# A change to a kernel

A Trainium2 kernel in Tile. Each change is traced through the code before it is run; then its result is given, and at the end why.

## The inputs

From the reference program:

~~~python
D_MODEL = 1024
BATCH = 1
SEQ = 1024
DEPTH = 1
DEC_BATCH = 8
DEC_SEQ = 4
PAST_LEN = 4096
PAGE_SIZE = 128
GDN_HEADS = 8
GDN_DK = 64
GDN_DV = 64
GDN_CONV = 4
GDN_CHUNK = 64
GDN_QK_DIM = GDN_HEADS * GDN_DK
GDN_V_DIM = GDN_HEADS * GDN_DV
GDN_CONV_DIM = 2 * GDN_QK_DIM + GDN_V_DIM
MLA_HEADS = 8
MLA_NOPE = 64
MLA_ROPE = 32
MLA_V = 64
MLA_KV_RANK = 128
MLA_Q_DIM = MLA_HEADS * (MLA_NOPE + MLA_ROPE)
ROPE_THETA = 10000.0
ATTN_Q_BLOCK = 128
MIX_WIDTH = GDN_V_DIM + MLA_HEADS * MLA_V
IN_SPLITS = (GDN_CONV_DIM, GDN_V_DIM, GDN_HEADS, GDN_HEADS, MLA_Q_DIM, MLA_KV_RANK, MLA_ROPE)
IN_DIM = sum(IN_SPLITS)
D_FF = 2816
N_MOD = 9
NORM_EPS = 1e-6
kernel_name = "hybrid_gdn_mla_macaron_adaln_step"
~~~

The reference program's inputs, by name, type and shape:

~~~text
x_prompt: float32 [1, 1024, 1024]
x_sample: float32 [8, 4, 1024]
cache_ckv: float32 [1, 320, 128, 128]
cache_krope: float32 [1, 320, 128, 32]
state_conv: float32 [1, 8, 3, 1536]
state_gdn: float32 [1, 8, 8, 64, 64]
page_table: int32 [8, 32]
c_prompt: float32 [1, 1024]
c_sample: float32 [8, 1024]
ada_w: float32 [1, 1024, 9216]
ada_b: float32 [1, 9216]
norm_ffn1: float32 [1, 1024]
ffn1_wi: float32 [1, 1024, 5632]
ffn1_wo: float32 [1, 2816, 1024]
norm_mix: float32 [1, 1024]
w_in: float32 [1, 1024, 2992]
gdn_conv_w: float32 [1, 4, 1536]
gdn_a_log: float32 [1, 8]
gdn_dt_bias: float32 [1, 8]
gdn_norm: float32 [1, 64]
mla_qn_norm: float32 [1, 64]
mla_qr_norm: float32 [1, 32]
mla_ckv_norm: float32 [1, 128]
mla_kr_norm: float32 [1, 32]
mla_kn_norm: float32 [1, 64]
mla_w_uk: float32 [1, 128, 8, 64]
mla_w_uv: float32 [1, 128, 8, 64]
w_out: float32 [1, 1024, 1024]
norm_ffn2: float32 [1, 1024]
ffn2_wi: float32 [1, 1024, 5632]
ffn2_wo: float32 [1, 2816, 1024]
~~~

## The kernel

This version passes the check below. Parts that the changes do not touch are left out, as marked.

~~~python
from contextlib import ExitStack
import numpy as np
import concourse.bass as bass
import concourse.tile as tile
from concourse import mybir
F32 = mybir.dt.float32
F32R = mybir.dt.float32r
I32 = mybir.dt.int32
AF = mybir.ActivationFunctionType
ALU = mybir.AluOpType
AX = mybir.AxisListType
PSUM = bass.MemoryType.PSUM
DRAM = bass.MemoryType.DRAM
P = 128
D = 1024
KT = D // P
NP = 1024
NSEQ = 8
NQ = 4
NS = NSEQ * NQ
NT = NP + NS
NB = 3
BW = NT // NB
NTL = 9
NMOD = 9
NROW = 1 + NSEQ
EPS = 1e-6
H = 8
PAST = 4096
CH = 2
# ... lines 31 to 37 stand in the diff
WMOD = (3, 1)
POT = ("BC", "B")
FLAG = (2, 2)
HLAG = (4, 2)
# ... lines 42 to 48 stand in the diff
MW = ("Pool",)
MX = ("Pool",)
MY = ("Pool",)
PACE = (1.85, 8.0)
def f(ap):
    return ap.bitcast(F32)
class Banks:
    def __init__(self, **pools):
        self.pools = pools
    def tile(self, shape, dtype, tag, name):
        return self.pools[tag].tile(shape, dtype, tag=tag, name=name)
class Kernel:
    def __init__(self, tc, ins, outs, dbg=None):
        self.tc, self.nc, self.i, self.o = tc, tc.nc, ins, outs
# ... lines 63 to 69 stand in the diff
        nc = self.nc
        hi = self.wsp.tile([P, *shape], F32R, tag="w", name="whi", bufs=self.wbufs)
        lo = self.wsp.tile([P, *shape], F32R, tag="w", name="wlo", bufs=self.wbufs)
        nc.scalar.copy(hi, raw)
        self.wcount += 1
        eng = nc.vector if self.wcount % WMOD[0] in WMOD[1:] else nc.gpsimd
        eng.tensor_tensor(out=lo, in0=raw, in1=f(hi), op=ALU.subtract)
        return hi, lo
    def load_cols(self, w, c0, n):
        raw = self.wraw.tile([P, KT, P], F32, tag="wraw", name="wraw")
        self.nc.sync.dma_start(out=raw[:, :, :n], in_=w[:, c0:c0 + n].rearrange("(k p) c -> p k c", p=P))
        return raw
    def load_rows(self, w, r0):
        raw = self.wraw.tile([P, D], F32, tag="wraw", name="wraw")
        self.nc.sync.dma_start(out=raw, in_=w[r0:r0 + P, :])
        return raw
    def mm3(self, out, whi, wlo, ahi, alo, first, last):
        nc = self.nc
        nc.tensor.matmul(out, whi, ahi, start=first, stop=False)
        nc.tensor.matmul(out, whi, alo, start=False, stop=False)
        nc.tensor.matmul(out, wlo, ahi, start=False, stop=last)
    def setup(self):
        nc, i = self.nc, self.i
        self.const = c = self.pool("const", bufs=1)
        self.ident = c.tile([P, P], F32, name="ident")
        nc.sync.dma_start(out=self.ident, in_=i["k_ident"])
        self.ones = c.tile([P, 1], F32, name="ones")
        nc.vector.memset(self.ones, 1.0)
        self.modT = c.tile([P, NMOD, KT, NROW], F32, name="modT")
        self.vecs = c.tile([P, P], F32, name="vecs")
        self.cT = c.tile([P, KT, 32], F32, name="cT")
        self.hp = self.pool("h", bufs=1)
        self.wbufs = WBUFS
    def weights(self):
        e = ExitStack()
        self.wraw = e.enter_context(self.tc.tile_pool(reuse_waits="tile", name="wraw", bufs=3))
        self.wsp = e.enter_context(self.tc.tile_pool(reuse_waits="tile", name="wsp", bufs=1))
        return e
    def residents(self):
        e = ExitStack()
# ... lines 110 to 117 stand in the diff
            b = at // BW
            m = min((b + 1) * BW, c0 + n) - at
            out.append((b, at - b * BW, m, at - c0))
            at += m
# ... lines 122 to 130 left out
    def rows_of(self, prompt, sample, p, t0, n):
        return prompt[0, t0:t0 + n, :] if p else sample.rearrange("s q d -> (s q) d")
# ... lines 133 to 135 left out
        for b, cb, n, parts in self.tok_tiles():
# ... lines 137 to 144 left out
                pt = ps.tile([P, 4, P], F32, tag="A", name="pt")
# ... lines 146 to 148 left out
    def small_vectors(self, tp, ps, tag):
        nc, i = self.nc, self.i
        rows = tp.tile([P, P], F32, tag="rows", name="rows")
# ... lines 152 to 155 left out
        pt = ps.tile([P, 4, P], F32, tag=tag, name="pt")
        nc.tensor.transpose(pt[:, 0, :], rows, self.ident)
        nc.vector.tensor_copy(self.vecs, pt[:, 0, :])
        crow = tp.tile([32, D], F32, tag="crow", name="crow")
        nc.vector.memset(crow, 0.0)
# ... lines 161 to 166 stand in the diff
        nc.vector.tensor_copy(self.cT, pt)
    def ada(self, m0, nm, tp, ps, tag, bufs=0):
        nc = self.nc
        w = self.i["ada_w"][0]
        acc = ps.tile([P, 512], F32, tag=tag, name="ada")
# ... lines 172 to 175 left out
                       else self.wraw.tile([P, 2, 512], F32, tag="wraw", name="adaw"))
# ... lines 177 to 184 left out
        pt = ps.tile([P, 4, 4, 32], F32, tag=tag, name="adaT")
        for q in range(4):
            nc.tensor.transpose(pt[:, q, :2 * nm, :].rearrange("p j r -> p (j r)"), row[:np_, q * P:(q + 1) * P], self.ident[:np_, :np_])
        bias = self.vecs[:, 0:72].rearrange("p (m k) -> p m k", k=KT)
# ... lines 189 to 195 left out
    def mod_finish(self, m):
        nc = self.nc
        v = self.modT[:, m]
        if m in (2, 8):
            nc.vector.tensor_scalar(v, v, 0.5, None, ALU.mult)
        elif m % 3 == 1:
# ... lines 202 to 259 stand in the diff
        n = BW if b < NB - 1 else BW - NS
        nc.vector.scalar_tensor_tensor(out=x[:, d, :n], in0=ps[:, :n], scalar=self.modT[:, m, d, 0:1], in1=x[:, d, :n],
                                       op0=ALU.mult, op1=ALU.add)
        if n < BW:
            t = tp.tile([P, NS], F32, tag="rt", name="rt", bufs=2)
# ... lines 265 to 282 stand in the diff
                        hook(3.5)
                s = tp.tile([P, BW], F32, tag="fs", name="fs", bufs=2)
                nc.scalar.activation(s, pg[:, 0, :BW], AF.Silu)
                a = tp.tile([P, BW], F32, tag="fa", name="fa", bufs=2)
                nc.vector.tensor_tensor(out=a, in0=s, in1=pg[:, 1, :BW], op=ALU.mult)
# ... lines 288 to 296 stand in the diff
                for d in range(KT):
                    po = ps.tile([P, 512], F32, tag=banks[d % len(banks)], name="po")
                    for n, (ff, act) in enumerate(chunk):
                        self.mm3(po[:, :BW], ws[n][0][:, d * P:(d + 1) * P], ws[n][1][:, d * P:(d + 1) * P],
# ... lines 301 to 333 stand in the diff
        npool = i["cache_ckv"].shape[1]
        self.ccv = i["cache_ckv"][0].rearrange("n (r t) c -> (n r) (t c)", t=8)
# ... lines 336 to 342 left out
        sel = tp.tile([8, P], F32, tag="rows", name="psel")
# ... lines 344 to 353 left out
        raw = tmp([P, 512], "sraw")
        nc.scalar.dma_start(out=raw, in_=src)
        hi = pool.tile([P, 512], F32R, name=name + "h")
        lo = pool.tile([P, 512], F32R, name=name + "l")
# ... lines 358 to 363 left out
    def proj_weights(self, eng=None):
# ... lines 365 to 368 left out
        raw = self.wraw.tile([P, KT, P], F32, tag="wraw", name="wraw")
        at = 0
# ... lines 371 to 373 left out
        hi = self.wsp.tile([P, KT, P], F32R, tag="w", name="whi", bufs=self.wbufs)
        lo = self.wsp.tile([P, KT, P], F32R, tag="w", name="wlo", bufs=self.wbufs)
        nc.scalar.copy(hi[:, :, :m], raw[:, :, :m])
        (eng or nc.gpsimd).tensor_tensor(out=lo[:, :, :m], in0=raw[:, :, :m], in1=f(hi[:, :, :m]), op=ALU.subtract)
        return hi, lo, m
    def proj(self, evac, ps, post=None):
        self.waiting.append((evac, post))
# ... lines 381 to 385 left out
        for b in range(NB):
            for (evac, post), (hi, lo, m) in zip(self.waiting, self.wready):
                pp = ps.tile([P, 512], F32, tag="A", name="pp")
# ... lines 389 to 396 left out
        self.waiting = []
# ... lines 398 to 408 left out
        for t0, n, sz in ((0, 4, P), (4, 4, P), (8, 1, NS)):
            pt = ps.tile([P, 4, P], F32, tag="B", name="ptk")
# ... lines 411 to 414 left out
    def rsqrt(self, y, v, t):
        nc = self.nc
        nc.vector.tensor_scalar(y.bitcast(I32), v.bitcast(I32), -0.5, float(0x5f3759df), ALU.mult, ALU.add)
        for _ in range(3):
            nc.vector.tensor_tensor(out=t, in0=y, in1=y, op=ALU.mult)
            nc.vector.scalar_tensor_tensor(out=t, in0=t, scalar=-0.5, in1=v, op0=ALU.mult, op1=ALU.mult)
            nc.vector.scalar_tensor_tensor(out=y, in0=t, scalar=1.5, in1=y, op0=ALU.add, op1=ALU.mult)
    def pow_rs(self, out, ss, n, scale, tp, post=None, bufs=2):
# ... lines 423 to 428 left out
    def bcast_load(self, pool, src, n, name):
        t = pool.tile([P, n], F32, name=name)
        self.nc.scalar.dma_start(out=t, in_=src.rearrange("(o n) -> o n", o=1).to_broadcast([P, n]))
        return t
# ... lines 433 to 445 stand in the diff
            nc.tensor.transpose(pt[:, m * 24:(m + 1) * 24], st[:, m * P:(m + 1) * P], self.ident[:24, :24])
        nc.vector.tensor_copy(self.stT, pt[:, 0:288].rearrange("p (m r) -> p m r", r=24))
        self.ncv = mp.tile([P, 12, 27], F32, name="ncv")
        self.zero3 = mp.tile([P, 3], F32, name="zero3")
# ... lines 450 to 456 stand in the diff
        for cp in range(2):
# ... lines 458 to 472 stand in the diff
        tb = mp.tile([P, NTL, 48], F32, name="tb")
# ... lines 474 to 479 left out
        sh = [P, NTL, H]
# ... lines 481 to 484 left out
        nc.scalar.activation(e, braw, AF.Exp, scale=-1.0)
# ... lines 486 to 492 left out
        s, s2, pz = tmp("gs"), tmp("gs2"), tmp("gp")
# ... lines 494 to 496 left out
        nc.vector.tensor_tensor(out=s2, in0=s, in1=s, op=ALU.mult)
        nc.vector.tensor_scalar(pz, s2, 2.0 / 17, 2.0 / 15, ALU.mult, ALU.add)
        for d in (13, 11, 9, 7, 5, 3, 1):
            nc.vector.tensor_tensor(out=pz, in0=pz, in1=s2, op=ALU.mult)
            nc.vector.tensor_scalar(pz, pz, 2.0 / d, None, ALU.add)
# ... lines 502 to 511 stand in the diff
        nc.tensor.matmul(pg[:, 1, :], self.k_ball, gp, start=True, stop=True)
        for cp in range(2):
            nc.tensor.matmul(pg[:, 2 + cp, :], self.cpsel[:, cp, :], gp, start=True, stop=True)
        self.gc = mp.tile([P, 8, H], F32, name="gc")
# ... lines 516 to 527 left out
        for hp in range(2):
# ... lines 529 to 531 left out
        pb = ps.tile([P, 512], F32, tag="B", name="pb")
# ... lines 533 to 544 left out
        sh = [P, 8, 2, 64]
# ... lines 546 to 554 left out
            pd = ps.tile([P, 512], F32, tag="B", name="pd")
# ... lines 556 to 570 left out
        W = NP + 3 + 7 * NSEQ
        raw = self.r(tp, [P, W], "raw")
# ... lines 573 to 581 left out
        W = NP + 3 + 7 * NSEQ
# ... lines 583 to 600 left out
        ss = tp.tile([P, NTL * 2], F32, tag="tss", name="tss", bufs=2)
# ... lines 602 to 624 left out
            pt = ps.tile([P, 512], F32, tag="B", name="pch")
# ... lines 626 to 631 left out
            pk = ps.tile([P, 8, 64], F32, tag="B", name="pk")
# ... lines 633 to 661 left out
        yt, y = self.taps(4 + m, raw, tp)
# ... lines 663 to 680 left out
        yt, y = self.taps(m, raw, tp)
# ... lines 682 to 705 left out
        yt, y = self.taps(8 + m, raw, tp)
# ... lines 707 to 718 left out
    def invert(self, tp, rp):
        nc = self.nc
        M = tp.tile([P, 2, 32, 32], F32, name="M")
# ... lines 722 to 752 left out
    def rope(self, r, n, out, tp, t0=0):
        nc = self.nc
        nt = r.shape[1]
        sh = [P, nt, n, 16]
        cs = self.k_rope[:, t0:t0 + nt, 0:16].unsqueeze(2).to_broadcast(sh)
        sn = self.k_rope[:, t0:t0 + nt, 16:32].unsqueeze(2).to_broadcast(sh)
        x1, x2 = r[:, :, :, 0:16], r[:, :, :, 16:32]
        t = [tp.tile(sh, F32, tag=f"rp{k}", name="rp", bufs=1) for k in range(4)]
# ... lines 761 to 768 left out
        nt = v.shape[1]
        ss = tp.tile([P, nt * n], F32, tag="hs", name="hs", bufs=2)
        c = max(1, 512 // (n * d))
        for t0 in range(0, nt, c):
# ... lines 773 to 778 left out
        sh = [P, nt, n, d]
# ... lines 780 to 803 left out
        sq = self.r(rp, [P, H, 96], "mqs")
        nc.scalar.activation(sq, q[:, 0], AF.Square)
        ss = tp.tile([P, 3, 2, H], F32, tag="hs2", name="hs2", bufs=2)
# ... lines 807 to 825 left out
    def mla_c_post(self, row, tp, mp, ps, rp):
# ... lines 827 to 836 left out
        nc.sync.dma_start(out=o["new_ckv_prompt"][0, 0].rearrange("(t p) c -> p t c", p=P), in_=c[:, 0:8, 0, :])
# ... lines 838 to 844 stand in the diff
                nc.tensor.transpose(pt[:, t * P:t * P + sz], c[:sz, t0 + t, 0, :], self.ident[:sz, :sz])
            w = (n - 1) * P + sz
            nc.scalar.copy(self.cTh[:, t0 * P:t0 * P + w], pt[:, :w])
            nc.vector.tensor_tensor(out=self.cTl[:, t0 * P:t0 * P + w], in0=pt[:, :w], in1=f(self.cTh[:, t0 * P:t0 * P + w]), op=ALU.subtract)
# ... lines 849 to 859 left out
        for t in range(NTL):
            yield
            sz = P if t < 8 else NS
            pk = ps.tile([P, 512], F32, tag="B", name="pkn")
            self.mm3(pk[:sz], self.cTh[:, t * P:t * P + sz], self.cTl[:, t * P:t * P + sz], self.wuk[0], self.wuk[1], True, True)
            sq = tp.tile([P, 512], F32, tag="knq", name="knq", bufs=1)
# ... lines 866 to 875 left out
            pv = ps.tile([P, 512], F32, tag="B", name="pv")
# ... lines 877 to 885 left out
    def proj_z(self, m, tp, ps):
        nc = self.nc
        zt = self.r(tp, [P, NT], "zt")
# ... lines 889 to 901 stand in the diff
        order = ORDER.split()
# ... lines 903 to 907 left out
        self.cs = c.tile([NS, P], F32, name="cs")
        self.krs = c.tile([NS, 32], F32, name="krs")
        self.csT = c.tile([P, NS], F32, name="csT")
        self.rsn = c.tile([NS, H], F32, name="rsn")
        with tc.tile_pool(reuse_waits="tile", name="pswa", bufs=4, space=PSUM) as pa, tc.tile_pool(reuse_waits="tile", name="pswb", bufs=4, space=PSUM) as pb, tc.tile_pool(reuse_waits="tile", name="mw", bufs=1) as mp, tc.tile_pool(reuse_waits="tile", name="tw", bufs=1) as tp:
            ps = Banks(A=pa, B=pb)
            def start(t, ml):
                m = int(t[1])
                if t[0] == "k":
                    self.conv(4 + m, tp, ps, lambda raw: self.gdn_k(m, raw, tp, ps))
                elif t[0] == "q":
                    self.conv(m, tp, ps, lambda raw: self.gdn_q(m, raw, tp, ps))
                elif t[0] == "v":
# ... lines 921 to 931 left out
            with tc.tile_pool(reuse_waits="tile", name="tw0", bufs=1) as t0:
# ... lines 933 to 943 left out
            with tc.tile_pool(reuse_waits="tile", name="ml", bufs=1) as ml:
# ... lines 945 to 967 left out
    def conv_rows(self, tp, ps):
        for g in range(3):
            pt = ps.tile([P, 4, P], F32, tag="B", name="pnc")
# ... lines 971 to 974 left out
            cs = slice(512 * g, 512 * g + 512)
# ... lines 976 to 979 left out
        for _ in range(n):
# ... lines 981 to 988 left out
    def mix_tiles(self):
        self.mix = [self.hp.tile([P, KT, BW], F32, tag=f"hi{b}", name=f"mix{b}") for b in range(NB)]
    def mix_at(self, k, rows, c0, n):
        return [(self.mix[b][rows, k, cb:cb + m], off, m) for b, cb, m, off in self.segs(c0, n)]
    def mix_split(self, b, tp):
# ... lines 994 to 1007 stand in the diff
        nc.scalar.activation(sq[:sz], o[:sz], AF.Square)
        ss = tp.tile([P, H], F32, tag="oss", name="oss", bufs=2)
        if sz < P:
            nc.vector.memset(ss, 1.0)
        nc.vector.tensor_reduce(out=ss[:sz], in_=sq[:sz].rearrange("p (h d) -> p h d", d=64), axis=AX.X, op=ALU.add)
# ... lines 1013 to 1021 left out
        pt = ps.tile([P, 4, P], F32, tag=tag, name="pot")
# ... lines 1023 to 1026 left out
    def scan_gen(self, tp, ps, tag):
        nc = self.nc
        S = tp.tile([P, 4, 64], F32, tag="S", name="S0", bufs=2)
        nc.vector.memset(S, 0.0)
        st = {}
# ... lines 1032 to 1085 left out
        for s in range(17):
# ... lines 1087 to 1100 left out
            S = tp.tile([P, 4, 64], F32, tag="S", name="S", bufs=2)
# ... lines 1102 to 1131 left out
            if s % 2 == 0 and s > 0:
                T = s // 2 - 1
# ... lines 1134 to 1139 left out
        for hp in range(2):
# ... lines 1141 to 1149 left out
        be, al = (qk[:, n, 0:NQ] for n in (4, 5))
# ... lines 1151 to 1204 left out
        tp.tile([P, 512], F32, tag="rl", name="rl", bufs=1)
        tp.tile([P, 8, 64], F32, tag="vld", name="vld", bufs=1)
# ... lines 1207 to 1210 left out
        tp.tile([P, 8, 96], F32, tag="mtok", name="mtok", bufs=2)
# ... lines 1212 to 1323 left out
        for _ in prep(0):
# ... lines 1325 to 1336 left out
    def sample_gen(self, tp, ps):
# ... lines 1338 to 1340 left out
        B = lambda shape, name: ps.tile(shape, F32, tag="B", name=name)
        NBUF = 6
        pieces, krs = [], []
        for shape, tag, n, dt in (([P, 2, 512], "sc", 1, F32), ([P, 2, 512], "pr", 1, F32), ([P, 512], "rx", 1, F32), ([P, 16, 32], "krh", 3, F32),
                                  ([P, 512], "ksq", 2, F32), ([P, 512], "khi", 2, F32R), ([P, 512], "klo", 2, F32R), ([P, 512], "krT", 1, F32)):
# ... lines 1346 to 1362 left out
        pt = B([P, 512], "pqg")
# ... lines 1364 to 1376 left out
        pa = B([P, H, NSEQ, NQ], "pqa")
# ... lines 1378 to 1423 left out
        nc.scalar.activation(sn, sn, AF.Exp, scale=scale)
        nc.vector.tensor_reduce(out=lst[:32, 1, :], in_=sn, axis=AX.X, op=ALU.add)
        for _ in range(NBUF):
# ... lines 1427 to 1515 left out
        def stats(s0, s1):
# ... lines 1517 to 1528 left out
            M, L = (J[:, n, 160:192] for n in range(2))
# ... lines 1530 to 1545 left out
                nc.vector.tensor_tensor(out=jn["W"][:p, n, s0:s1], in0=self.k_sel32[:p].unsqueeze(1).to_broadcast([p, ns, 32]),
                                        in1=pw[:p, n, :ns].unsqueeze(2).to_broadcast([p, ns, 32]), op=ALU.mult)
# ... lines 1548 to 1552 left out
                nc.tensor.matmul(o, ctx[:, s, :], jn["W"][:, 0, s, :], start=True, stop=False)
# ... lines 1554 to 1558 left out
        prev = None
# ... lines 1560 to 1604 left out
        po = B([P, 4, NS], "pjo")
# ... lines 1606 to 1621 left out
    def mixer_heads(self):
# ... lines 1623 to 1625 left out
        with tc.tile_pool(reuse_waits="tile", name="mc", bufs=1) as mc:
# ... lines 1627 to 1640 left out
            with tc.tile_pool(reuse_waits="tile", name="sq", bufs=1, side="right") as sq, tc.tile_pool(reuse_waits="tile", name="psq", bufs=PSQ, space=PSUM) as pq:
                smp = self.sample_gen(sq, pq)
                with tc.tile_pool(reuse_waits="tile", name="mpp", bufs=1) as mp, tc.tile_pool(reuse_waits="tile", name="psm", bufs=1, space=PSUM) as ps:
                    with tc.manual_schedule(engines={getattr(mybir.EngineType, e) for e in MX}):
                        self.together([(self.mla_prompt_gen(mp, ps), 1)], (smp, RATIO[0]))
                with tc.tile_pool(reuse_waits="tile", name="sc", bufs=1) as sp, tc.tile_pool(reuse_waits="tile", name="pss", bufs=SCB, space=PSUM) as ps:
                    with tc.manual_schedule(engines={getattr(mybir.EngineType, e) for e in MY}):
# ... lines 1648 to 1671 stand in the diff
    same = p[:, None] // 64 == p[None] // 64
    d = {"k_ident": e(np.eye(P)), "k_sel16": e(16.0 * (p[None] // 16 == np.arange(8)[:, None])), "k_mod16": e((p % 16)[:, None]),
         "k_lcum": e(same & (p[:, None] <= p[None])), "k_ball": e(same), "k_lm": e(p[:, None] % 64 <= np.arange(64)[None]),
         "k_causal": e(np.where(p[None] <= p[:, None], 0.0, -1e30)), "k_causalT": e(np.where(p[None] >= p[:, None], 0.0, -1e30)),
         "k_low": e(np.tril(np.ones((32, 32))).reshape(1, 1024)), "k_nident": e(-np.eye(P)), "k_eye8": e(np.eye(8)),
# ... lines 1677 to 1683 left out
def body(tc, ins, outs):
    k = Kernel(tc, ins, outs)
    nc = tc.nc
    with k.ctx:
        k.setup()
        k.dram()
        def run(gen):
            for _ in gen:
# ... lines 1692 to 1699 stand in the diff
                            run(k.ada(0, 2, tp, ps, "C", 7))
                        k.load_x(ps, "C")
                        k.small_vectors(tp, ps, "C")
# ... lines 1703 to 1708 stand in the diff
                                yield from k.ada(m, 2, tk, ps, "C")
                        started = []
                        bg, credit = background(), [0.0]
                        def hook(us):
                            credit[0] += us
# ... lines 1714 to 1725 stand in the diff
        k.mixer_heads()
        with k.weights(), k.residents():
# ... lines 1728 to 1737 stand in the diff
        "norm_ffn2", "ffn2_wi", "ffn2_wo"]
_OUTS = {"y_prompt": (1, NP, D), "y_sample": (NSEQ, NQ, D), "new_ckv_prompt": (1, 1, NP, P), "new_krope_prompt": (1, 1, NP, 32),
         "new_conv_prompt": (1, 1, 3, 1536), "new_gdn_prompt": (1, 1, H, 64, 64), "new_ckv_sample": (1, NSEQ, NQ, P),
         "new_krope_sample": (1, NSEQ, NQ, 32), "new_conv_sample": (1, NSEQ, 3, 1536), "new_gdn_sample": (1, NSEQ, H, 64, 64)}
def kernel(**inputs):
# ... lines 1743 to 1745 left out
    arrays, ins, outs = {}, {}, {}
    given = {n: np.ascontiguousarray(inputs[n]) for n in _INS}
    given.update(_consts())
    for n, a in given.items():
        arrays[n] = a
        ins[n] = nc.dram_tensor(n, a.shape, mybir.dt.from_np(a.dtype), kind="ExternalInput").ap()
    for n, shape in _OUTS.items():
        outs[n] = nc.dram_tensor(n, shape, F32, kind="ExternalOutput").ap()
# ... lines 1754 to 1757 left out
~~~

## The check

Each version is built for the chip and then run in the instruction-level simulator with its race detector on. The run must end, and the outputs must be finite and agree with the reference within bounds. A version can fail by a data race, a semaphore race, a deadlock, NaN or inf, wrong values, a read of memory that it has not written, or a refusal by the build. The simulator fills memory that was never written with NaN and refuses most reads of bytes that still belong to an earlier tile. Tile gives a tile its slot at its first write; tiles of one tag take their slots in the order in which the code first writes them, while other ready work may be reordered; a deadlock over slots is found when the kernel is built. The race detector takes semaphore waits and drains, with what follows from them, as order. Queue order serves between TensorE's matmuls and transposes, except in the row-tile case below; on another engine it does not order a compute instruction's write after an earlier compute instruction's read, whatever the distance. It also counts as data races, when nothing orders them, two engines on one PSUM bank and 32-partition quadrant, reads included; two matmuls from different row tiles of one tiling mode into one bank and quadrant; and two Pool instructions in which different Q7 cores both read or both write the same 16 partitions, the cores being counted from each operand's start partition. A wait on an engine's compute instruction covers its earlier compute instructions. Most reads of SBUF or PSUM bytes last written under another tensor's name are refused, padding included.

## Change 1, to the kernel above

~~~diff
--- before.py
+++ after.py
@@ -31,7 +31,7 @@
 ORDER = "k0 k1 m0 m1 k2 k3 c0 m2 I0 m3 m4 m5 F0 q0 q1 q2 q3 v0 v1 v2 v3 z0 z1 z2 z3"
 PSQ = 3
 ADDP = 2
-WENG = 0
+WENG = 1
 LOP = (0, 2, 3, 5)
 LAG = (1, 2, 1)
 RATIO = (1.7, 4.0, 1.0)
@@ -42,7 +42,11 @@
 WBUFS = 8
 RBUFS = 10
 SCB = 4
-NTB = 5
+NTB = 4
+PB = {(1, 2): ("s0", "a0"), (2, 2): ("s1",), (2, 7): ("s2", "a1", "a2")}
+WFIRST = 2
+DSQ = 6
+NSB = 3
 GAP = 3
 NPRE = 3
 KEEP = 1
@@ -63,7 +67,7 @@
         self.dbg = dbg or (lambda name, ap: None)
         self.ctx = ExitStack()
         self.wcount = 0
-        self.hhi, self.hlo = [None] * NB, [None] * NB
+        self.hhi, self.hlo, self.nacc, self.nr = ([None] * NB for _ in range(4))
     def pool(self, name, **kw):
         return self.ctx.enter_context(self.tc.tile_pool(reuse_waits="tile", name=name, **kw))
     def split(self, raw, shape):
@@ -110,8 +114,8 @@
         xp = e.enter_context(self.tc.tile_pool(reuse_waits="tile", name="xp", bufs=1, side="right"))
         self.xb = [xp.tile([P, KT, BW], F32, name=f"x{b}") for b in range(NB)]
         return e
-    def r(self, tp, shape, name):
-        return tp.tile(shape, F32, tag="r", name=name, bufs=self.rbufs)
+    def r(self, tp, shape, name, dt=F32):
+        return tp.tile(shape, dt, tag="r", name=name, bufs=RBUFS)
     def segs(self, c0, n):
         out, at = [], c0
         while at < c0 + n:
@@ -161,6 +165,7 @@
         nc.sync.dma_start(out=crow[0:1, :], in_=i["c_prompt"])
         nc.sync.dma_start(out=crow[1:NROW, :], in_=i["c_sample"])
         nc.scalar.activation(crow, crow, AF.Silu)
+        self.alog = self.const.tile([P, H], F32, name="alog")
         pt = ps.tile([P, KT, 32], F32, tag=tag, name="pt")
         for k in range(KT):
             nc.tensor.transpose(pt[:, k, :], crow[:, k * P:(k + 1) * P], self.ident[:32, :32])
@@ -202,58 +207,72 @@
             g = self.vecs[:, 72 + 8 * (m // 3):80 + 8 * (m // 3)].unsqueeze(2).to_broadcast([P, KT, NROW])
             nc.vector.scalar_tensor_tensor(out=v, in0=v, scalar=1.0, in1=g, op0=ALU.add, op1=ALU.mult)
     def norm(self, mscale, mshift, tp, ps, between=None):
-        nc = self.nc
-        W = BW // 4
-        ss = ps.tile([P, 512], F32, tag="C", name="ss")
         for b in range(NB):
-            x = self.xb[b]
-            acc = tp.tile([P, BW], F32, tag="nacc", name="nacc", bufs=2)
-            eng = nc.gpsimd if b < ADDP else nc.vector
-            for g in range(4):
-                sq = tp.tile([P, 2, BW], F32, tag="nsq", name="nsq", bufs=NTB)
-                nc.scalar.activation(sq, x[:, 2 * g:2 * g + 2, :], AF.Square)
-                if g == 0:
-                    eng.tensor_tensor(out=acc, in0=sq[:, 0], in1=sq[:, 1], op=ALU.add)
-                else:
-                    for k in range(2):
-                        eng.tensor_tensor(out=acc, in0=acc, in1=sq[:, k], op=ALU.add)
-            for q in range(4):
-                nc.tensor.matmul(ss[:W, 4 * b + q:4 * b + q + 1], acc[:, q * W:(q + 1) * W], self.ones, start=True, stop=True)
-        v, r, t = (tp.tile([W, 4 * NB], F32, tag=n, name=n, bufs=1) for n in ("nv", "nr", "nq"))
-        nc.vector.tensor_scalar(v, ss[:W, 0:4 * NB], 1.0 / D, EPS, ALU.mult, ALU.add)
-        self.rsqrt(r, v, t)
+            self.norm_squares(b, tp)
+        self.norm_sums(range(NB), tp, ps)
         if between:
             between()
         for b in range(NB):
-            x = self.xb[b]
-            rb = ps.tile([P, 512], F32, tag="B" if b == 2 else "C", name="rb")
+            self.norm_apply(b, mscale, mshift, tp, ps)
+    def norm_squares(self, b, tp, k=0, n=KT, eng=None):
+        nc = self.nc
+        x = self.xb[b]
+        eng = eng or (nc.gpsimd if b < ADDP else nc.vector)
+        for k in range(k, k + n, 2):
+            m = min(n, 2)
+            sq = tp.tile([P, 2, BW], F32, tag="nsq", name="nsq", bufs=NSB)
+            nc.scalar.activation(sq[:, :m], x[:, k:k + m, :], AF.Square)
+            if k == 0:
+                self.nacc[b] = acc = tp.tile([P, BW], F32, tag="nacc", name="nacc", bufs=NB)
+                eng.tensor_tensor(out=acc, in0=sq[:, 0], in1=sq[:, 1], op=ALU.add)
+            else:
+                acc = self.nacc[b]
+                for j in range(m):
+                    eng.tensor_tensor(out=acc, in0=acc, in1=sq[:, j], op=ALU.add)
+    def norm_sums(self, blocks, tp, ps):
+        nc = self.nc
+        W = BW // 4
+        ss = ps.tile([P, 512], F32, tag="C", name="ss")
+        n = 4 * len(blocks)
+        for at, b in enumerate(blocks):
             for q in range(4):
-                nc.tensor.transpose(rb[:, q * W:(q + 1) * W], r[:, 4 * b + q:4 * b + q + 1].to_broadcast([W, P]), self.ident[:W, :W])
-            hi = self.hp.tile([P, KT, BW], F32R, tag=f"hi{b}", name=f"hhi{b}")
-            lo = self.hp.tile([P, KT, BW], F32R, tag=f"lo{b}", name=f"hlo{b}")
-            n = BW if b < NB - 1 else BW - NS
-            if n < BW:
-                t = tp.tile([P, KT, NS], F32, tag="nts", name="nts", bufs=1)
-                nc.vector.tensor_tensor(out=t, in0=x[:, :, n:], in1=rb[:, n:BW].unsqueeze(1).to_broadcast([P, KT, NS]), op=ALU.mult)
-                for m, op in ((mscale, ALU.mult), (mshift, ALU.add)):
-                    for k in range(KT):
-                        nc.vector.tensor_tensor(out=t[:, k].rearrange("p (s q) -> p s q", q=NQ), in0=t[:, k].rearrange("p (s q) -> p s q", q=NQ),
-                                                in1=self.modT[:, m, k, 1:].unsqueeze(2).to_broadcast([P, NSEQ, NQ]), op=op)
-                nc.scalar.copy(hi[:, :, n:], t)
-                nc.vector.tensor_tensor(out=lo[:, :, n:], in0=t, in1=f(hi[:, :, n:]), op=ALU.subtract)
-            for k in range(KT):
-                t = tp.tile([P, BW], F32, tag="nsq", name="nt", bufs=NTB)
-                nc.vector.scalar_tensor_tensor(out=t[:, :n], in0=x[:, k, :n], scalar=self.modT[:, mscale, k, 0:1], in1=rb[:, :n],
-                                               op0=ALU.mult, op1=ALU.mult)
-                sh = self.modT[:, mshift, k, 0:1]
-                if k in LOP:
-                    nc.scalar.activation(t[:, :n], t[:, :n], AF.Identity, bias=sh)
-                    nc.scalar.copy(hi[:, k, :n], t[:, :n])
-                    nc.gpsimd.tensor_tensor(out=lo[:, k, :n], in0=t[:, :n], in1=f(hi[:, k, :n]), op=ALU.subtract)
-                else:
-                    nc.scalar.activation(hi[:, k, :n], t[:, :n], AF.Identity, bias=sh)
-                    nc.vector.scalar_tensor_tensor(out=lo[:, k, :n], in0=t[:, :n], scalar=sh, in1=f(hi[:, k, :n]), op0=ALU.add, op1=ALU.subtract)
-            self.hhi[b], self.hlo[b] = hi, lo
+                nc.tensor.matmul(ss[:W, 4 * at + q:4 * at + q + 1], self.nacc[b][:, q * W:(q + 1) * W], self.ones, start=True, stop=True)
+        v, r, t = (tp.tile([W, 4 * NB], F32, tag=n, name=n, bufs=2)[:, 0:n_] for n, n_ in (("nv", n), ("nr", n), ("nq", n)))
+        nc.vector.tensor_scalar(v, ss[:W, 0:n], 1.0 / D, EPS, ALU.mult, ALU.add)
+        self.rsqrt(r, v, t)
+        for at, b in enumerate(blocks):
+            self.nr[b] = r[:, 4 * at:4 * at + 4]
+    def norm_apply(self, b, mscale, mshift, tp, ps, turn=0):
+        nc = self.nc
+        W = BW // 4
+        x = self.xb[b]
+        rb = ps.tile([P, 512], F32, tag="B" if b == 2 else "C", name="rb")
+        for q in range(4):
+            nc.tensor.transpose(rb[:, q * W:(q + 1) * W], self.nr[b][:, q:q + 1].to_broadcast([W, P]), self.ident[:W, :W])
+        hi = self.hp.tile([P, KT, BW], F32R, tag=f"hi{(b + turn) % NB}", name=f"hhi{b}")
+        lo = self.hp.tile([P, KT, BW], F32R, tag=f"lo{b}", name=f"hlo{b}")
+        n = BW if b < NB - 1 else BW - NS
+        if n < BW:
+            t = tp.tile([P, KT, NS], F32, tag="nts", name="nts", bufs=1)
+            nc.vector.tensor_tensor(out=t, in0=x[:, :, n:], in1=rb[:, n:BW].unsqueeze(1).to_broadcast([P, KT, NS]), op=ALU.mult)
+            t4 = t.rearrange("p k (s q) -> p k s q", q=NQ)
+            for m, op in ((mscale, ALU.mult), (mshift, ALU.add)):
+                nc.vector.tensor_tensor(out=t4, in0=t4, in1=self.modT[:, m, :, 1:].unsqueeze(3).to_broadcast([P, KT, NSEQ, NQ]), op=op)
+            nc.scalar.copy(hi[:, :, n:], t)
+            nc.vector.tensor_tensor(out=lo[:, :, n:], in0=t, in1=f(hi[:, :, n:]), op=ALU.subtract)
+        for k in range(KT):
+            t = tp.tile([P, BW], F32, tag="nt", name="nt", bufs=NTB)
+            nc.vector.scalar_tensor_tensor(out=t[:, :n], in0=x[:, k, :n], scalar=self.modT[:, mscale, k, 0:1], in1=rb[:, :n],
+                                           op0=ALU.mult, op1=ALU.mult)
+            sh = self.modT[:, mshift, k, 0:1]
+            if k in LOP:
+                nc.scalar.activation(t[:, :n], t[:, :n], AF.Identity, bias=sh)
+                nc.scalar.copy(hi[:, k, :n], t[:, :n])
+                nc.gpsimd.tensor_tensor(out=lo[:, k, :n], in0=t[:, :n], in1=f(hi[:, k, :n]), op=ALU.subtract)
+            else:
+                nc.scalar.activation(hi[:, k, :n], t[:, :n], AF.Identity, bias=sh)
+                nc.vector.scalar_tensor_tensor(out=lo[:, k, :n], in0=t[:, :n], scalar=sh, in1=f(hi[:, k, :n]), op0=ALU.add, op1=ALU.subtract)
+        self.hhi[b], self.hlo[b] = hi, lo
     def residual(self, b, d, m, ps, tp):
         nc = self.nc
         x = self.xb[b]
@@ -265,18 +284,17 @@
             nc.vector.tensor_tensor(out=t.rearrange("p (s q) -> p s q", q=NQ), in0=ps[:, n:BW].rearrange("p (s q) -> p s q", q=NQ),
                                     in1=self.modT[:, m, d, 1:].unsqueeze(2).to_broadcast([P, NSEQ, NQ]), op=ALU.mult)
             nc.vector.tensor_tensor(out=x[:, d, n:], in0=x[:, d, n:], in1=t, op=ALU.add)
-    def ffn(self, wi, wo, mgate, tp, ps, hook=lambda us: None, after=None, each=None, banks="B"):
+    def ffn(self, wi, wo, mgate, tp, ps, each, hook=lambda us: None, banks="B"):
         nc = self.nc
         nf = wo.shape[0] // P
         self.wcount = 0
         F = wo.shape[0]
-        def up(ff):
-            gw = self.split(self.load_cols(wi, ff * P, P), (KT, P))
-            uw = self.split(self.load_cols(wi, F + ff * P, P), (KT, P))
-            res = []
-            for b in range(NB):
+        def up(ffs):
+            ws = [[self.split(self.load_cols(wi, g * F + ff * P, P), (KT, P)) for g in range(2)] for ff in ffs]
+            res = [[] for _ in ffs]
+            for b, n in ((b, n) for b in range(NB) for n in range(len(ffs))):
                 pg = ps.tile([P, 2, 512], F32, tag="A", name="pg")
-                for g, (whi, wlo) in enumerate((gw, uw)):
+                for g, (whi, wlo) in enumerate(ws[n]):
                     for k in range(KT):
                         self.mm3(pg[:, g, :BW], whi[:, k, :], wlo[:, k, :], self.hhi[b][:, k, :], self.hlo[b][:, k, :], k == 0, k == KT - 1)
                     if g == 0:
@@ -288,9 +306,9 @@
                 hl = tp.tile([P, 2, BW], F32R, tag="a", name="ahl", bufs=8)
                 nc.scalar.copy(hl[:, 0], a)
                 nc.vector.tensor_tensor(out=hl[:, 1], in0=a, in1=f(hl[:, 0]), op=ALU.subtract)
-                res.append(hl)
+                res[n].append(hl)
                 hook(3.5)
-            return res
+            return list(zip(ffs, res))
         def down(chunk, last=False):
             ws = [self.split(self.load_rows(wo, ff * P), (D,)) for ff, _ in chunk]
             for b in range(NB):
@@ -301,33 +319,34 @@
                                  act[b][:, 0], act[b][:, 1], n == 0, n == len(chunk) - 1)
                     self.residual(b, d, mgate, po, tp)
                     hook(0.45 * len(chunk))
-                if last and each:
-                    each(b)
-            if last and after:
-                after()
+                    if last:
+                        each(b, d)
         chunks = [list(range(c, min(c + CH, nf))) for c in range(0, nf, CH)]
         prev = None
         for c in chunks:
-            cur = []
-            for n, ff in enumerate(c):
-                cur.append((ff, up(ff)))
-                if n == 0 and prev is not None:
-                    down(prev)
+            if prev is None:
+                prev = up(c)
+                continue
+            cur = up(c[:1])
+            down(prev)
+            for ff in c[1:]:
+                cur += up([ff])
             prev = cur
         down(prev, True)
-    def store_y(self, ps, tag, block):
+    def store_y(self, ps, tag, block, halves):
         nc = self.nc
         for b, cb, n, parts in self.tok_tiles():
             if b != block:
                 continue
             yt = self.wraw.tile([P, D], F32, tag="wraw", name="yt")
-            for g in range(2):
+            for g in halves:
                 pt = ps.tile([P, 4, P], F32, tag=tag, name="pt")
                 for k in range(4):
                     nc.tensor.transpose(pt[:n, k, :], self.xb[b][:, 4 * g + k, cb:cb + n], self.ident)
-                nc.vector.tensor_copy(yt[:n, 512 * g:512 * g + 512], pt[:n].rearrange("p a b -> p (a b)"))
+                (nc.vector.tensor_copy if (g + cb // P) % 2 else nc.scalar.copy)(yt[:n, 512 * g:512 * g + 512], pt[:n].rearrange("p a b -> p (a b)"))
+            cs = slice(512 * halves[0], 512 * halves[-1] + 512)
             for r, m, p, t0 in parts:
-                nc.sync.dma_start(out=self.rows_of(self.o["y_prompt"], self.o["y_sample"], p, t0, m), in_=yt[r:r + m])
+                nc.sync.dma_start(out=self.rows_of(self.o["y_prompt"], self.o["y_sample"], p, t0, m)[:, cs], in_=yt[r:r + m, cs])
     def key_tables(self, tp, ps, tag):
         nc, i = self.nc, self.i
         c = self.const
@@ -433,13 +452,13 @@
     def mixer_consts(self, mp, tp, ps):
         nc, i = self.nc, self.i
         rows = tp.tile([48, P], F32, tag="cw", name="cw")
-        nc.scalar.dma_start(out=rows, in_=i["gdn_conv_w"][0].rearrange("j (m c) -> (j m) c", c=P))
+        nc.sync.dma_start(out=rows, in_=i["gdn_conv_w"][0].rearrange("j (m c) -> (j m) c", c=P))
         pt = ps.tile([P, 4, P], F32, tag="B", name="pt")
         nc.tensor.transpose(pt[:, 0, 0:48], rows, self.ident[:48, :48])
         self.convw = mp.tile([P, 4, 12], F32, name="convw")
         nc.vector.tensor_copy(self.convw, pt[:, 0, 0:48].rearrange("p (j m) -> p j m", m=12))
         st = tp.tile([24, 1536], F32, tag="stc", name="stc")
-        nc.scalar.dma_start(out=st, in_=i["state_conv"][0].rearrange("s j c -> (s j) c"))
+        nc.sync.dma_start(out=st, in_=i["state_conv"][0].rearrange("s j c -> (s j) c"))
         self.stT = mp.tile([P, 12, 24], F32, name="stT")
         pt = ps.tile([P, 512], F32, tag="B", name="pt")
         for m in range(12):
@@ -450,7 +469,7 @@
         nc.vector.memset(self.zero3, 0.0)
         for nm, shape in (("k_lcum", [P, P]), ("k_ball", [P, P]), ("k_lm", [P, 64]), ("k_rope", [P, NTL, 32])):
             t = mp.tile(shape, F32, name=nm)
-            nc.scalar.dma_start(out=t, in_=i[nm])
+            nc.sync.dma_start(out=t, in_=i[nm])
             setattr(self, nm, t)
         self.cpsel = mp.tile([P, 2, P], F32, name="cpsel")
         nc.vector.memset(self.cpsel, 0.0)
@@ -458,15 +477,14 @@
             nc.vector.memset(self.cpsel[cp * 64:cp * 64 + 64, cp, :], 1.0)
         self.g_q = mp.tile([P, 96], F32, name="g_q")
         for n, nm, d in ((0, "mla_qn_norm", 64), (64, "mla_qr_norm", 32)):
-            nc.scalar.dma_start(out=self.g_q[:, n:n + d], in_=i[nm][0].rearrange("(o n) -> o n", o=1).to_broadcast([P, d]))
+            nc.sync.dma_start(out=self.g_q[:, n:n + d], in_=i[nm][0].rearrange("(o n) -> o n", o=1).to_broadcast([P, d]))
         self.g_ckv = self.bcast_load(mp, i["mla_ckv_norm"][0], P, "g_ckv")
         self.g_kr = self.bcast_load(mp, i["mla_kr_norm"][0], 32, "g_kr")
         self.g_kn = self.bcast_load(self.keep, i["mla_kn_norm"][0], 64, "g_kn")
         for nm, shape in (("k_nmask", [NS, NQ]), ("k_seq", [NS, NSEQ]), ("k_sel32", [P, 32])):
             t = self.keep.tile(shape, F32, name=nm)
-            nc.scalar.dma_start(out=t, in_=i[nm])
+            nc.sync.dma_start(out=t, in_=i[nm])
             setattr(self, nm, t)
-        self.g_alog = self.bcast_load(mp, i["gdn_a_log"][0], H, "g_alog")
         self.g_dt = self.bcast_load(mp, i["gdn_dt_bias"][0], H, "g_dt")
     def gates(self, row, mp, tp, ps):
         nc = self.nc
@@ -502,10 +520,8 @@
         nc.vector.tensor_tensor(out=pz, in0=pz, in1=s, op=ALU.mult)
         nc.vector.scalar_tensor_tensor(out=pz, in0=z, scalar=0.0, in1=pz, op0=ALU.max, op1=ALU.add)
         yield
-        al = mp.tile([P, H], F32, name="al")
-        nc.scalar.activation(al, self.g_alog, AF.Exp)
         self.g = new("g")
-        nc.vector.scalar_tensor_tensor(out=self.g, in0=pz, scalar=-1.0, in1=al.unsqueeze(1).to_broadcast(sh), op0=ALU.mult, op1=ALU.mult)
+        nc.vector.scalar_tensor_tensor(out=self.g, in0=pz, scalar=-1.0, in1=self.alog.unsqueeze(1).to_broadcast(sh), op0=ALU.mult, op1=ALU.mult)
         gp = self.g[:, 0:8, :].rearrange("p t h -> p (t h)")
         pg = ps.tile([P, 4, 64], F32, tag="B", name="pg")
         nc.tensor.matmul(pg[:, 0, :], self.k_lcum, gp, start=True, stop=True)
@@ -838,7 +854,7 @@
         nc.sync.dma_start(out=o["new_ckv_sample"][0].rearrange("s q c -> (s q) c"), in_=c[:NS, 8, 0, :])
         nc.gpsimd.tensor_copy(self.cs, c[:NS, 8, 0, :])
         yield
-        self.cTh, self.cTl = (rp.tile([P, NT], F32R, tag="r", name=nm, bufs=self.rbufs) for nm in ("cTh", "cTl"))
+        self.cTh, self.cTl = (self.r(rp, [P, NT], nm, F32R) for nm in ("cTh", "cTl"))
         for t0, n, sz in ((0, 4, P), (4, 4, P), (8, 1, NS)):
             pt = ps.tile([P, 512], F32, tag="B", name="pct")
             for t in range(n):
@@ -889,13 +905,12 @@
         self.proj(lambda b, pp, mm: nc.scalar.activation(zt[:, b * BW:(b + 1) * BW], pp[:, :BW], AF.Silu), ps)
         nc.scalar.dma_start(out=self.z_d[m], in_=zt)
     def mixer_start(self):
-        self.rbufs = RBUFS
         self.wready, self.active, self.held = [], [], []
         self.done = {"k": 0, "m": 0, "n": 0}
         self.waiting, self.together_n = [], 3
         first = {"k": 512, "q": 0, "v": 1024, "c": 2832, "m": 2064, "z": 1536}
         self.worder = [[(2048, 16), (2960, 32)]] + [[(first[t[0]] + int(t[1]) * P, P)] for t in ORDER.split() if t[0] in first]
-        while len(self.wready) < 3:
+        while len(self.wready) < WFIRST:
             self.wready.append(self.proj_weights(WENG and self.nc.vector))
     def mixer_in(self):
         nc, tc = self.nc, self.tc
@@ -994,14 +1009,15 @@
         nc = self.nc
         m = self.mix[b]
         if b == 0:
-            hi = tp.tile([P, KT, BW], F32R, name="mhi0")
+            his = [tp.tile([P, 2, BW], F32R, tag="a", name="mhi0", bufs=8) for _ in range(4)]
         else:
             hi = self.hp.tile([P, KT, BW], F32R, tag=f"hi{b - 1}", name=f"mhi{b}")
+            his = [hi[:, k:k + 2] for k in range(0, KT, 2)]
         lo = self.hp.tile([P, KT, BW], F32R, tag=f"lo{b}", name=f"mlo{b}")
-        for k in range(0, KT, 2):
-            nc.scalar.copy(hi[:, k:k + 2], m[:, k:k + 2])
-            nc.vector.tensor_tensor(out=lo[:, k:k + 2], in0=m[:, k:k + 2], in1=f(hi[:, k:k + 2]), op=ALU.subtract)
-        return hi, lo
+        for k, hi in zip(range(0, KT, 2), his):
+            nc.scalar.copy(hi, m[:, k:k + 2])
+            nc.vector.tensor_tensor(out=lo[:, k:k + 2], in0=m[:, k:k + 2], in1=f(hi), op=ALU.subtract)
+        return his, lo
     def gdn_out(self, o, sz, c0, tp, ps, tag):
         nc = self.nc
         sq = tp.tile([P, 512], F32, tag="osq", name="osq", bufs=1)
@@ -1648,24 +1664,31 @@
                         self.together([(self.scan_gen(sp, ps, "S"), 1), (self.gdn_sample(sp, ps, "S"), RATIO[2])], (smp, RATIO[1]))
                     for _ in smp:
                         pass
-    def mixer_out(self, tp, ps, after):
-        wo = self.i["w_out"][0]
+    def mixer_out(self, tp, tn, ps):
+        nc, wo = self.nc, self.i["w_out"][0]
         parts = [self.mix_split(b, tp) for b in range(NB)]
         def product(b, d, w):
             po = ps.tile([P, 512], F32, tag="B", name="po")
             for k in range(KT):
-                self.mm3(po[:, :BW], w[0][:, k, :], w[1][:, k, :], parts[b][0][:, k, :], parts[b][1][:, k, :], k == 0, k == KT - 1)
+                self.mm3(po[:, :BW], w[0][:, k, :], w[1][:, k, :], parts[b][0][k // 2][:, k % 2], parts[b][1][:, k, :], k == 0, k == KT - 1)
             self.residual(b, d, 5, po, tp)
         load = lambda d: self.split(self.load_cols(wo, d * P, P), (KT, P))
         for d in range(KT - 3):
             w = load(d)
             for b in range(NB):
                 product(b, d, w)
+                if d % 2:
+                    self.norm_squares(b, tn, d - 1, 2, nc.gpsimd)
         ws = [load(d) for d in range(KT - 3, KT)]
         for b in range(NB):
             for n, w in enumerate(ws):
                 product(b, KT - 3 + n, w)
-        after()
+                self.norm_squares(b, tn, *((KT - 4, 2), (KT - 2, 1), (KT - 1, 1))[n], nc.vector)
+                if b and n == 0:
+                    self.norm_sums([b - 1], tn, ps)
+                    self.norm_apply(b - 1, 7, 6, tn, ps, NB - 1)
+        self.norm_sums([NB - 1], tn, ps)
+        self.norm_apply(NB - 1, 7, 6, tn, ps, NB - 1)
 def _consts():
     p = np.arange(P)
     e = lambda a: np.ascontiguousarray(a, dtype=np.float32)
@@ -1692,8 +1715,10 @@
                 pass
         with k.weights():
             with k.residents():
-                with tc.tile_pool(reuse_waits="tile", name="ps1", bufs=2, space=PSUM) as ps, \
+                with tc.tile_pool(reuse_waits="tile", name="ps1a", bufs=2, space=PSUM) as pa, tc.tile_pool(reuse_waits="tile", name="ps1b", bufs=2, space=PSUM) as pb, \
+                        tc.tile_pool(reuse_waits="tile", name="ps1c", bufs=2, space=PSUM) as pc, \
                         tc.tile_pool(reuse_waits="tile", name="tn", bufs=1, side="right") as tn:
+                    ps = Banks(A=pa, B=pb, C=pc)
                     with tc.tile_pool(reuse_waits="tile", name="t0", bufs=1) as tp:
                         def modulation():
                             k.key_tables(tp, ps, "C")
@@ -1703,6 +1728,8 @@
                         k.norm(1, 0, tn, ps, modulation)
                     with tc.tile_pool(reuse_waits="tile", name="t1", bufs=1) as tp, tc.tile_pool(reuse_waits="tile", name="tk", bufs=1) as tk:
                         def background():
+                            raw = k.bcast_load(tk, ins["gdn_a_log"][0], H, "g_alog")
+                            nc.scalar.activation(k.alog, raw, AF.Exp)
                             yield from k.ada(2, 1, tk, ps, "C")
                             started.append(1)
                             for m in (3, 5, 7):
@@ -1714,12 +1741,17 @@
                             while credit[0] > 0:
                                 next(bg, None)
                                 credit[0] -= PACE[len(started)]
-                        def after():
-                            run(bg)
-                            k.norm(4, 3, tn, ps, k.mixer_start)
-                            for b in range(NB):
+                        def each(b, d):
+                            if b == d == 0:
+                                run(bg)
+                                k.mixer_start()
+                            if d % 2:
+                                k.norm_squares(b, tn, d - 1, 2, nc.gpsimd if d < DSQ - b // 2 * 2 else nc.vector)
+                            for what in PB.get((b, d), ()):
+                                (k.norm_sums if what[0] == "s" else lambda c, *a: k.norm_apply(c[0], 4, 3, *a))([int(c) for c in what[1:]], tn, ps)
+                            if d == KT - 1:
                                 nc.sync.dma_start(out=k.x_d[b], in_=k.xb[b].rearrange("p k t -> p (k t)"))
-                        k.ffn(ins["ffn1_wi"][0], ins["ffn1_wo"][0], 2, tp, ps, hook, after)
+                        k.ffn(ins["ffn1_wi"][0], ins["ffn1_wo"][0], 2, tp, ps, each, hook)
             k.keep = k.ctx.enter_context(tc.tile_pool(reuse_waits="tile", name="keep", bufs=1, side="right"))
             with tc.manual_schedule(engines={getattr(mybir.EngineType, e) for e in MW}):
                 k.mixer_in()
@@ -1728,10 +1760,14 @@
             for b in range(NB):
                 nc.sync.dma_start(out=k.xb[b].rearrange("p k t -> p (k t)"), in_=k.x_d[b])
             with tc.tile_pool(reuse_waits="tile", name="ps2", bufs=2, space=PSUM) as ps:
-                with tc.tile_pool(reuse_waits="tile", name="to", bufs=1) as tp:
-                    k.mixer_out(tp, ps, lambda: k.norm(7, 6, tp, ps))
-                with tc.tile_pool(reuse_waits="tile", name="t2", bufs=1) as tp:
-                    k.ffn(ins["ffn2_wi"][0], ins["ffn2_wo"][0], 8, tp, ps, each=lambda b: k.store_y(ps, "C", b), banks=POT[0])
+                with tc.tile_pool(reuse_waits="tile", name="t2", bufs=1) as tp, tc.tile_pool(reuse_waits="tile", name="tn2", bufs=1) as tn:
+                    k.mixer_out(tp, tn, ps)
+                    def finished(b, d):
+                        if b < NB - 1 and d == KT - 1:
+                            k.store_y(ps, "C", b, (0, 1))
+                        elif b == NB - 1 and d % 4 == 3:
+                            k.store_y(ps, "C", b, (d // 4,))
+                    k.ffn(ins["ffn2_wi"][0], ins["ffn2_wo"][0], 8, tp, ps, finished, banks=POT[0])
 _INS = ["x_prompt", "x_sample", "cache_ckv", "cache_krope", "state_conv", "state_gdn", "page_table", "c_prompt", "c_sample",
         "ada_w", "ada_b", "norm_ffn1", "ffn1_wi", "ffn1_wo", "norm_mix", "w_in", "gdn_conv_w", "gdn_a_log", "gdn_dt_bias", "gdn_norm",
         "mla_qn_norm", "mla_qr_norm", "mla_ckv_norm", "mla_kr_norm", "mla_kn_norm", "mla_w_uk", "mla_w_uv", "w_out",
~~~

### Trace

1. The diff in order.
   - Constants: `WENG` is 1 (`lo` of the weights that `mixer_start` prefetches moves to Vector), `NTB` 4, and new `PB`, `WFIRST`, `DSQ`, `NSB`.
   - `__init__`: lists `nacc` and `nr`. `r()` takes a dtype and uses `RBUFS`.
   - `small_vectors`: const tile `alog`.
   - `norm` splits into `norm_squares`, `norm_sums`, `norm_apply`; tags `nsq` 3, `nt` 4, `nacc` 3, `nv`/`nr`/`nq` 2; `turn` rotates the `hi` tag.
   - `ffn`: `up` takes a list, `each(b, d)` runs per column tile.
   - `store_y` takes halves and alternates Vector and Scalar copies.
   - `mixer_consts`: loads move to the sync queue, `g_alog` is gone; `gates` reads `self.alog`; `cTh`/`cTl` go through `r`.
   - `mixer_start` prefetches two weights. `mix_split` puts block 0 in four `a` tiles. `mixer_out` interleaves the norm.
   - `body`: three PSUM pools behind `Banks`, new callbacks, `t2` and `tn2` open together.

2. PSUM room. `pg` is `[P, 2, 512]` F32, 4 KiB, two banks, with two slots: 4 banks. B and C have two slots of one bank each. The sum is 8 of 8. `ps2` keeps the same three tags at two slots, also 8. `Banks.tile` accepts shape, dtype, tag and name only; every printed call through it passes just those.

3. Do the squares cover each column tile once? In `norm`, `range(0, 8, 2)` gives 0, 2, 4, 6 with `m` = 2. In ffn1, d = 1, 3, 5, 7 passes `d - 1, 2`: one trip each, and `k == 0` allocates at d = 1. In `mixer_out`, d = 1 and 3 cover 0..3; then `(4, 2)`, `(6, 1)`, `(7, 1)` run after products d = 5, 6, 7. With n = 1, `sq[:, :1]` is written and j takes only 0. All eight are counted, each after its residual.

4. Can a sum run early or an accumulator be lost? `PB[(1, 2)]` runs s0 after (0, 7). `(2, 2)` runs s1 after (1, 7). At (2, 7) `norm_squares` precedes the `PB` loop, so s2 has all eight. `nacc` has three slots for three live blocks. `nr` allocations are: the first norm, s0, s1, s2. s1 takes the first norm's slot, whose readers are long past; s2 takes s0's slot, read last by a0 at (1, 2). a1 then reads s1's slot, still live. In `mixer_out` each pair of sums and apply closes before the slot returns.

5. The generator `for n, n_ in (("nv", n), ...)` evaluates its outer tuple in the function's scope, so `n_` is 12 or 4 and `n` inside is the name. `rsqrt` gets equal slices and bitcasts 4-byte to 4-byte. `nr[b]` is `r[:, 4 * at:4 * at + 4]`, matching the columns `4 * at + q` that the matmuls wrote. Each of those matmuls is a complete group; the Trainium skill's PSUM page says a `first_mm` clears bits and not data, so neighbouring columns survive.

6. Does `norm_apply(0, 4, 3)` overwrite a live `hi0`? Every `up` has been written before `down(prev, True)`, and `down`'s matmuls read only `act` and weights. So `hi0`, `lo0` are free once the last `up` ends. Modulations 3 and 4 are complete at the latest when `run(bg)` at (0, 0) returns, ahead of (1, 2).

7. Tags in `mixer_out`. `mix[0..2]` sit in hi0..hi2; `mhi1` takes hi0 and `mhi2` takes hi1 after their mixes are split. With turn 2, block 0 goes to hi2 (mix[2] already split) and lo0 (last read by `product(0, 7)`). It is written at b = 1, n = 0, after that product. Block 1 takes hi0 and lo1 at b = 2, n = 0, after `product(1, 7)`. Block 2 takes hi1 and lo2 after all products. No wait points forward in code.

8. Deadlock over `a` in ffn. `up(c)` makes 6 tiles, `up(c[:1])` 3 more: 9 against 8 slots before `down(prev)`. Is that a cycle? The ninth tile's first write waits for `down` block 0, whose matmuls need only tiles already written and weight splits that do not depend on the ninth. Ready work may be reordered past the waiting copy. The old order also reached nine. Now the first two tiles are block 0's pair, freed first by `down`. In ffn2 the four `mhi0` tiles share the tag and are freed by `product(0, 7)`.

9. Weight slots. The first `up` splits two ffs by two halves into hi and lo: 8 of 8, freed by its own matmuls. In the last `down`, `ws` holds 4; `mixer_start` at (0, 0) adds `WFIRST` 2 by 2 = 4. Eight again, and nothing else in ffn1 asks for `w` afterwards. In `mixer_out`, three late loads hold 6, all written before use.

10. Does two prefetched weights starve `proj`? `zip(self.waiting, self.wready)` truncates if fewer are ready than wait, with `together_n` 3. The lines that top up `wready` are left out, so nothing is concluded from them.

11. `alog`: its first write is `nc.scalar.activation(k.alog, raw, AF.Exp)`, from a `bcast_load` into `tk`. The background is drained by `run(bg)` before the mixer, so `gates` reads written bytes under that name. `[P, H]` broadcast over the tiles matches the former `al`. The added lines precede the first yield, so the count of yields before modulation 2 is unchanged; before the first `down`, nine (block, ff) passes still feed `hook`.

12. Operand legality. `t4` and `modT[:, m, :, 1:].unsqueeze(3)` have three free dims (KT, NSEQ, NQ), and the latter's steps 9, 1, 0 cannot merge. The DVE page gives the tensor-tensor layout three-dimensional patterns, and the SBUF page has the partitions carried apart from the element steps, so this fits. `nc.gpsimd` adds touch only SBUF. Scalar copies from PSUM in `store_y` are legal. All new Pool operands start at partition 0, so cores do not cross among them.

13. `store_y`. For the last block d = 3 stores half 0, whose columns 0..3 are final; d = 7 stores half 1. `cs` is 0:512 then 512:1024, and only the written half of `yt` is read. `yt` rotates in `wraw`.

14. Space. `tn` keeps 14080 bytes for squares and products, and gains 1408 for `nacc` and 192 for the small ones. In the last phase `t2` at about 28 KB and `tn2` at about 19.6 KB now coexist, where `to` held about 29.6 KB. With h 67584, x 33792, wraw 12288, wsp 32768 the printed part is about 194.5 KB of about 212,800 bytes, before `const` and `keep`. Those are partly left out, so the total cannot be formed.

15. Weighing. No printed line yields a race, a cycle or an unwritten read. The riskiest new access is the `hi` rotation in `mixer_out`, closed by `tag=f"hi{(b + turn) % NB}"` with hi2 free after the split. The remaining risk lies in unseen space and the unseen `wready` refill. The forecast is that the version passes.

Verdict before the run: it passes the check (chance of passing: 77 in 100).

### Result

The version passed the check.

## Why change 1 passed

A near version deadlocked:

~~~text
DeadlockException: Deadlock detected!
Tile mqs_9974 (needed by I-9975, InstActivation from kernel.py::823) is waiting for a slot of tag 'r3' of pool 'r3' (bufs=3); all of that tag's slots are held by low_9174, mq_9972, raw_9690.
Tile wraw_10878 (needed by I-10879, InstDMACopy from kernel.py::390) is waiting for a slot of tag 'wraw' (without tag= or offset=, a tile's tag is its name) of pool 'wraw' (bufs=3); all of that tag's slots are held by wraw_10122, wraw_10374, wraw_10626.
Tile pp_10728 (needed by I-10729, InstMatmult from kernel.py::91) is waiting for a slot of tag 'A' of pool 'pswa' (bufs=4); all of that tag's slots are held by pp_10380, pp_10476, pp_10531, pp_10632.
[cut]
~~~

From that version to this one (the hunks that bear on the fault; 9 others are left out):

~~~diff
--- before.py
+++ after.py
@@ -115,7 +116,5 @@
         return e
     def r(self, tp, shape, name, dt=F32):
-        n = self.rcount % RBUFS
-        self.rcount += 1
-        return self.r3.tile(shape, dt, tag="r3", name=name, bufs=3) if n < 3 else tp.tile(shape, dt, tag="r", name=name, bufs=RBUFS - 3)
+        return tp.tile(shape, dt, tag="r", name=name, bufs=RBUFS)
     def segs(self, c0, n):
         out, at = [], c0
@@ -908,5 +906,4 @@
         nc.scalar.dma_start(out=self.z_d[m], in_=zt)
     def mixer_start(self):
-        self.rcount = 0
         self.wready, self.active, self.held = [], [], []
         self.done = {"k": 0, "m": 0, "n": 0}
@@ -928,5 +925,5 @@
         self.csT = c.tile([P, NS], F32, name="csT")
         self.rsn = c.tile([NS, H], F32, name="rsn")
-        with tc.tile_pool(reuse_waits="tile", name="pswa", bufs=4, space=PSUM) as pa, tc.tile_pool(reuse_waits="tile", name="pswb", bufs=4, space=PSUM) as pb, tc.tile_pool(reuse_waits="tile", name="r3", bufs=1) as self.r3, tc.tile_pool(reuse_waits="tile", name="mw", bufs=1) as mp, tc.tile_pool(reuse_waits="tile", name="tw", bufs=1) as tp:
+        with tc.tile_pool(reuse_waits="tile", name="pswa", bufs=4, space=PSUM) as pa, tc.tile_pool(reuse_waits="tile", name="pswb", bufs=4, space=PSUM) as pb, tc.tile_pool(reuse_waits="tile", name="mw", bufs=1) as mp, tc.tile_pool(reuse_waits="tile", name="tw", bufs=1) as tp:
             ps = Banks(A=pa, B=pb)
             def start(t, ml):
~~~

The place that could most easily have broken is the pool behind `r`, which change 1 rewrites. Its line `return tp.tile(shape, dt, tag="r", name=name, bufs=RBUFS)` keeps one tag with ten slots (`RBUFS = 10`), as the kernel before did through `self.rbufs`. Now `cTh` and `cTl` also come through it. A request can then use any of the ten slots that has been released.

The near version counted requests and sent three of every ten to a separate pool: `self.r3.tile(... bufs=3) if n < 3`, the rest to a tag of `RBUFS - 3`. The capacity is still ten, but a request is tied to its group. The message gives the result: `mqs_9974` waits for tag `r3`, all three slots held by `low_9174`, `mq_9972`, `raw_9690`. A free slot among the other seven could not serve it; whether one was free is not printed. The waits for `wraw` and `A` in the same message are likely knock-on, since a stalled user releases neither.

The rule, from the message and the statement of how Tile works: a tile needs a slot of its own tag at its first write, and tiles of one tag take slots in code order. Other lines of change 1 (`PB`, `alog`, `store_y`) are not named in the printed part of the message, and the passing run includes them. Nine other hunks between the near version and this one are not printed.

On a chip. No chip run of this version is shown, and a pass in the simulator leaves that open.

The trace in hindsight. The forecast was right, but no step decided the risk that the near version exposes: step 1 lists `r()` and no later step traces its tag. Steps 4, 6, 7 and 8 do close the norm, `hi` and `a` slots from printed lines. Recounted: nine `a` tiles against eight slots, eight `w` slots full twice, and 194560 bytes in the printed part all hold. Step 8 relied on reordering of ready work, while steps 10 and 14 left open the unprinted refill of `wready` and the unprinted space; the result settles that all three hold in the check.

To carry over. When a change touches how slots of a shared tag are handed out, check whether a request can still use any free slot or is tied to a smaller group that long-lived tiles may fill, since the same total number of slots does not keep it free of deadlock.
